# A change to a kernel

A Trainium2 kernel in Tile. Each change is traced through the code before it is run; then its result is given, and at the end why.

## The inputs

From the reference program:

~~~python
D_MODEL = 2048
BATCH = 1
SEQ = 256
DEPTH = 1
D_MIX = D_MODEL
D_SSD = D_MIX // 2
SSD_HEAD_DIM = 64
SSD_HEADS = D_SSD // SSD_HEAD_DIM
SSD_GROUPS = 2
SSD_HEADS_PER_GROUP = SSD_HEADS // SSD_GROUPS
SSD_STATE = 128
SSD_CONV = 5
SSD_CHUNK = 128
SSD_CONV_DIM = D_SSD + 2 * SSD_GROUPS * SSD_STATE
D_POOL = D_MIX - D_SSD
POOL_WINDOWS = (2, 4, 8, 16)
POOL_GROUPS = len(POOL_WINDOWS)
POOL_GROUP_DIM = D_POOL // POOL_GROUPS
D_IN_PROJ = D_SSD + SSD_CONV_DIM + 2 * SSD_HEADS + D_POOL
D_FF = 5632
FFN_CONV = 3
D_PLE = 256
EPS = 1e-6
kernel_name = "hybrid_ssd_pool_convglu_encoder_block"
F32 = jnp.float32
_drawn_inputs = setup_inputs
def setup_inputs(seed: int = 0) -> dict:
    key = jax.random.key(seed)
    ks = jax.random.split(key, 24)
    nrm = lambda k, shape, s: jax.random.normal(k, shape, F32) * s
    gain = lambda k: 1.0 + 0.02 * jax.random.normal(k, (DEPTH, D_MODEL), F32)
    dt0 = jnp.exp(jax.random.uniform(ks[6], (DEPTH, 2, SSD_HEADS), F32,
                                     np.log(1e-3).astype(np.float32), np.log(1e-1).astype(np.float32)))
    dt_bias = dt0 + jnp.log(-jnp.expm1(-dt0))
    return {
        "x": jax.random.normal(ks[0], (BATCH, SEQ, D_MODEL), F32),
        "p": jax.random.normal(ks[1], (DEPTH, BATCH, SEQ, D_PLE), F32),
        "mix_norm_pre": gain(ks[2]),
        "mix_norm_post": gain(ks[3]),
        "w_in": nrm(ks[4], (DEPTH, D_MODEL, D_IN_PROJ), D_MODEL ** -0.5),
        "ssd_conv_w": nrm(ks[5], (DEPTH, SSD_CONV, SSD_CONV_DIM), SSD_CONV ** -0.5),
        "ssd_conv_b": nrm(ks[7], (DEPTH, SSD_CONV_DIM), 0.02),
        "ssd_dt_bias": dt_bias,
        "ssd_a_log": jnp.log(jax.random.uniform(ks[8], (DEPTH, 2, SSD_HEADS), F32, 1.0, 16.0)),
        "ssd_d": 1.0 + 0.1 * jax.random.normal(ks[9], (DEPTH, SSD_HEADS), F32),
        "ssd_norm": 1.0 + 0.02 * jax.random.normal(ks[10], (DEPTH, D_SSD), F32),
        "pool_w": nrm(ks[11], (DEPTH, POOL_GROUPS, POOL_GROUP_DIM, POOL_GROUP_DIM), POOL_GROUP_DIM ** -0.5),
        "pool_scale": 1.0 + 0.1 * jax.random.normal(ks[12], (DEPTH, D_POOL), F32),
        "w_out": nrm(ks[13], (DEPTH, D_MIX, D_MODEL), D_MIX ** -0.5),
        "ffn_norm_pre": gain(ks[14]),
        "ffn_norm_post": gain(ks[15]),
        "w_ffn_up": nrm(ks[16], (DEPTH, D_MODEL, 2 * D_FF), D_MODEL ** -0.5),
        "ffn_conv_w": nrm(ks[17], (DEPTH, FFN_CONV, D_FF), FFN_CONV ** -0.5),
        "ffn_conv_b": nrm(ks[18], (DEPTH, D_FF), 0.02),
        "w_ffn_down": nrm(ks[19], (DEPTH, D_FF, D_MODEL), D_FF ** -0.5),
        "ple_norm_pre": gain(ks[20]),
        "w_ple_gate": nrm(ks[21], (DEPTH, D_MODEL, D_MODEL), D_MODEL ** -0.5),
        "w_ple": nrm(ks[22], (DEPTH, D_PLE, D_MODEL), D_PLE ** -0.5),
        "ple_norm_post": gain(ks[23]),
    }
def setup_inputs(seed=0):
    import zlib
    import numpy as np
    out = dict(_drawn_inputs(seed))
    spreads = {}
    factors = {'mix_norm_pre': 2.885,
     'mix_norm_post': 4.029,
     'ssd_conv_b': 3.502,
     'ssd_norm': 5.457,
     'ffn_norm_pre': 3.78,
     'ffn_norm_post': 18.029,
     'ffn_conv_b': 5.53,
     'ple_norm_pre': 32.761,
     'ple_norm_post': 91.025,
     'ssd_d': 25.444}
    for name, (base, spread) in spreads.items():
        noise = np.random.default_rng([zlib.crc32(name.encode()), seed]).standard_normal(out[name].shape)
        drawn = base * np.exp(spread * noise) if base else spread * noise
        out[name] = __import__('jax').numpy.asarray(drawn.astype(out[name].dtype))
    for name, factor in factors.items():
        out[name] = (out[name] * factor).astype(out[name].dtype)
    return out
~~~

## The kernel

This version passes the check below. Parts that the changes do not touch are left out, as marked.

~~~python
from contextlib import ExitStack, contextmanager, nullcontext
import numpy as np
import concourse.bacc as bacc
import concourse.bass as bass
import concourse.tile as tile
from concourse import mybir
from concourse.bass_utils import run_bass_kernel_spmd
from concourse.masks import make_identity
F32 = mybir.dt.float32
F32R = mybir.dt.float32r
AF = mybir.ActivationFunctionType
ALU = mybir.AluOpType
ORDERED = (mybir.EngineType.Activation, mybir.EngineType.DVE, mybir.EngineType.SP)
P = 128
L = 256
D = 2048
NK = D // P
DSSD = 1024
H = 16
DFF = 5632
NF = DFF // P
NPIECES = DFF // 32
DPLE = 256
WINDOWS = (2, 4, 8, 16)
EPS = 1e-6
NAMES = [
# ... lines 27 to 31 left out
V_MIX, V_SCW, V_SCB, V_SN, V_PS, V_FN = 0, 16, 76, 88, 96, 104
V_FCW, V_PN, V_FCB, V_N = 120, 252, 268, 312
def pool_matrix():
    m = np.zeros((len(WINDOWS), L, L), np.float32)
    for gi, k in enumerate(WINDOWS):
        for t in range(L):
            lo, hi = max(t - k // 2, 0), min(t + (k - k // 2), L)
            m[gi, lo:hi, t] = np.float32(1.0) / np.float32(hi - lo)
            m[gi, t, t] -= 1.0
    return m
def build(nc, a, out):
# ... lines 43 to 46 left out
    with tile.TileContext(nc) as tc, \
            tc.tile_pool(name="const", bufs=1) as cp, \
            tc.tile_pool(name="weights", bufs=1) as wp, \
            tc.tile_pool(name="pages", bufs=1) as gp, \
            tc.tile_pool(name="small", bufs=1) as sp, \
            tc.tile_pool(name="dram", bufs=1, space=bass.MemoryType.DRAM) as dp, \
            ExitStack() as early, \
            tc.tile_pool(name="pmain", bufs=6, space=bass.MemoryType.PSUM) as pm, \
            tc.tile_pool(name="pmisc", bufs=2, space=bass.MemoryType.PSUM) as pc:
        def ins(r):
            return getattr(r, "ins", r)
        def page(name, dtype=F32):
            return gp.tile([P, 2048], dtype, tag="pg", bufs=13, name=name)
        def mid(name, dtype=F32):
            return gp.tile([P, 1024], dtype, tag="mid", bufs=3, name=name)
        def tiny(name, n=2):
            return sp.tile([P, n], F32, tag="tiny", bufs=40, name=name)
        def main(name):
            return [pm.tile([P, 512], F32, tag="main", name=f"{name}_{i}") for i in range(2)]
        def misc(name):
            return pc.tile([P, 512], F32, tag="misc", name=name)
        def mm(o, lhsT, rhs, start, stop):
            last["pe"] = ins(nc.tensor.matmul(o, lhsT, rhs, start=start, stop=stop, skip_group_check=True))
        ep = early.enter_context(tc.tile_pool(name="early", bufs=1))
        mhalf = cp.tile([P, 4], F32, name="mhalf")
        nc.gpsimd.memset(mhalf, -0.5)
        ident = cp.tile([P, P], F32, name="ident")
        make_identity(nc, ident)
        r0 = wp.tile([P, 2048], F32, tag="raw", bufs=3, name="dtur0")
# ... lines 76 to 83 left out
        xt = [ep.tile([P, V_SCW + L], F32, name="xt0")] + [page(f"xt{i}") for i in (1, 2)]
        vt = cp.tile([P, V_N - V_SCW], F32, name="vt")
        small = ep.tile([P, 89 + 512], F32, name="small")
        last, sums_ = {}, {}
        def load(dst, src, ahead=False):
            with tc.issue_after(last["dma"]) if last and not ahead else nullcontext():
                return ins(nc.sync.dma_start(dst, src))
        def x_part(k):
            return xt[0][:, V_SCW:] if k == 0 else xt[1 + k // 9][:, (k - 1) % 8 * L:((k - 1) % 8 + 1) * L]
        def xload(k0, k1):
            c = ((k0 - 1) % 8) * L
            last["dma"] = load(xt[1 + k0 // 9][:, c:c + (k1 - k0) * L],
                               a["x_cols"][:, V_SCW + k0 * L:V_SCW + k1 * L])
# ... lines 97 to 100 left out
        def vec(i):
            return xt[0][:, i:i + 1] if i < V_SCW else vt[:, i - V_SCW:i - V_SCW + 1]
        spare, ready = {}, {}
        def split(name, src, nel, cuts=()):
# ... lines 105 to 108 left out
            else:
                hi = wp.tile([P, 1056], F32R, tag="whi", bufs=5, name=f"{name}h")
                lo = wp.tile([P, 1056], F32R, tag="wlo", bufs=5, name=f"{name}l")
            for c0, c1 in zip((0, *cuts), (*cuts, nel)):
                s = slice(c0, c1)
                last["act"] = ins(nc.scalar.copy(hi[:, s], src[:, s]))
                last["dve"] = ins(nc.vector.tensor_sub(lo[:, s], src[:, s], hi[:, s].bitcast(F32)))
            return hi, lo
        def raw(name, src=None):
            r = wp.tile([P, 2048], F32, tag="raw", bufs=3, name=name)
            if src is not None:
                last["dma"] = load(r, src, True)
            return r
        class Panel:
            def __init__(self, name, nk=NK):
                self.hi = [page(f"{name}h{i}", F32R) for i in range(0, nk, 8)]
                self.lo = [page(f"{name}l{i}", F32R) for i in range(0, nk, 8)]
            def __call__(self, k):
                s = slice((k % 8) * L, (k % 8 + 1) * L)
                return self.hi[k // 8][:, s], self.lo[k // 8][:, s]
        class Pairs:
            def __init__(self, name):
                self.pages = [page(f"{name}{i}", F32R) for i in range(0, NK, 4)]
            def both(self, k):
                return self.pages[k // 4][:, k % 4 * 512:(k % 4 + 1) * 512]
            def __call__(self, k):
                s = self.both(k)
                return s[:, :L], s[:, L:]
        def put(dst, src, scale):
            hi, lo = dst
            return (ins(nc.scalar.activation(hi, src, AF.Identity, scale=scale)),
                    ins(nc.vector.scalar_tensor_tensor(lo, src, scale, hi.bitcast(F32),
                                                       op0=ALU.mult, op1=ALU.subtract)))
# ... lines 142 to 144 left out
        def in_order():
            block = nc.cur_bb.bb.instructions
            seen = {i.name for i in block}
            yield
            for i in block:
                if i.name in seen or i.engine not in ORDERED:
                    continue
                if i.engine in chain:
                    tc.add_manual_dep(i, chain[i.engine].name,
                                      mybir.DependencyInfo(mybir.DependencyClass.NoSync, mybir.DependencyReason.DATA),
                                      reason="in_order")
                chain[i.engine] = i
        def aside():
            for job in (work.pop(0) if work else ()):
                job()
        def columns(acc):
            c = 0
            for o in acc:
                yield o, c
                c += o.shape[-1]
        def block_sums(name, w, c0, k, held):
            pg = []
            def fetch():
                r = page(f"{name}b{c0}_{k}")
                pg.append(r)
                load(r, w[c0 // 1024, k // 2])
            def add():
                add_blocks(pg[0])
                if held:
                    sums_[name, c0, k] = pg[0], True
            def store():
                if not held:
                    t = dp.tile([P, 2048], F32, tag=f"{name}s{c0}_{k}", bufs=1, name=f"{name}s{c0}_{k}")
                    nc.gpsimd.dma_start(t, pg[0])
                    sums_[name, c0, k] = t, False
            return fetch, add, store
        def add_blocks(r):
            v = r.rearrange("p (b c) -> p b c", b=4)
            for i, j in ((1, 0), (0, 3), (3, 1), (2, 3)):
                nc.vector.tensor_add(v[:, i], v[:, i], v[:, j])
        def seven_products(name, stage, w, k0, c0, a_, acc, alt, start, stop):
# ... lines 186 to 199 left out
            t31 = split(f"{name}c", t[:, :1024], 1024)
            for x, (wh, wl), c, o, own in (
                    ("a11", b11, 0, alt[0], True), ("a12", b2, 0, acc[0][0], False), ("a22", t42, 0, acc[1][0], False),
                    ("s4", b2, 512, acc[0][1], False), ("s2", t42, 512, alt[3], True), ("s1", t31, 512, alt[1], True),
                    ("s3", t31, 0, alt[2], True)):
                xh, xl = a_[x]
                for q, (xx, ww) in enumerate(((xh, wh), (xh, wl), (xl, wh))):
                    mm(o, xx, ww[:, c:c + 512], own and start and q == 0, own and stop and q == 2)
        def combine(name, acc, alt, cut):
            m = [mid(f"{name}v{i}") for i in range(2)]
            p1, s16, s165, s167 = (m[i // 2][:, i % 2 * 512:(i % 2 + 1) * 512] for i in range(4))
            add, sub = nc.vector.tensor_add, nc.vector.tensor_sub
            nc.scalar.copy(p1, alt[0])
            sub(s16, p1, alt[3])
            add(acc[0][0], acc[0][0], p1)
# ... lines 215 to 225 left out
        def token_major(name, w, c0, ks, get, acc, tail=1, fast=(), alt=None, sums=None, at=()):
            group, nu = [], len(ks) // 2
            for u in range(nu):
# ... lines 229 to 237 left out
                for j in range(2):
                    group.append((k0 + j, *split(f"{name}{k0}_{j}", r and r[:, j * 1024:(j + 1) * 1024], 1024)))
                if nu - tail <= u < nu - 1:
                    continue
                order = [(t, o, g, q) for t in range(2) for o in columns(acc[t]) for g in group for q in range(3)] \
                    if u == nu - 1 or u - 1 in fast[-1:] else \
                    [(t, o, g, q) for g in group for t in range(2) for q in range(3) for o in columns(acc[t])]
                for t, (o, c), (k, wh, wl), q in order:
                    xh, xl = (v[:, t * P:(t + 1) * P] for v in get(k))
                    xx, ww = ((xh, wh), (xh, wl), (xl, wh))[q]
                    c = (c + 512 * (k + 1)) % 1024
                    mm(o, xx, ww[:, c:c + o.shape[-1]], k == ks[0] and q == 0, k == ks[-1] and q == 2)
                if u - 1 in fast[-1:]:
                    combine(name, acc, alt, nu - tail == u + 1 and tail > 1)
                group = []
                aside()
            if nu in at:
                at[nu]()
        def feature_major(name, w, get, acc):
            for u in range(4):
                r = raw(f"{name}r{u}", w[u])
                for j in range(2):
                    wh, wl = split(f"{name}{u}_{j}", r[:, j * 1024:(j + 1) * 1024], 1024)
                    for kk in range(2):
                        k = 4 * u + 2 * j + kk
                        xh, xl = get(k)
                        for f in range(4):
                            s = slice(kk * 512 + f * P, kk * 512 + (f + 1) * P)
                            for q, (ww, xx) in enumerate(((wh, xh), (wh, xl), (wl, xh))):
                                mm(acc[f // 2][:, f % 2 * L:(f % 2 + 1) * L], ww[:, s], xx,
                                   k == 0 and q == 0 and f % 2 == 0, k == NK - 1 and q == 2)
                aside()
        def feature_pairs(n, part, get, acc):
            wh, wl = part
            for kk in range(4):
                k = 4 * n + kk
                for f in range(2):
                    s = slice(kk * 256 + f * P, kk * 256 + (f + 1) * P)
                    mm(acc[f], wh[:, s], get.both(k), k == 0, False)
                    mm(acc[f][:, L:], wl[:, s], get(k)[0], False, k == NK - 1)
        def total(o, acc):
            for f in range(2):
                nc.scalar.copy(o[:, f * L:(f + 1) * L], acc[f][:, L:])
                nc.vector.tensor_add(o[:, f * L:(f + 1) * L], o[:, f * L:(f + 1) * L], acc[f][:, :L])
        def rms(name, parts, scale, n=1):
            base = EPS
            for i, q in enumerate(parts):
                m = tiny(f"{name}m{i}", n)
                nc.gpsimd.tensor_scalar(m, q, scale, base, op0=ALU.mult, op1=ALU.add)
                base = m
            r = tiny(f"{name}r", n)
            nc.gpsimd.tensor_tensor(r, m, mhalf[:, :n], op=ALU.pow)
            return r
        def panel_part(name, pan, src, vcol, k0, k1):
            first = None
            for k in range(k0, k1, 2):
                ps = misc(f"{name}t{k}")
                for j in range(2):
                    for t in range(2):
                        nc.tensor.transpose(ps[:, (2 * j + t) * P:(2 * j + t + 1) * P],
                                            src[t][:, (k + j) * P:(k + j + 1) * P], ident)
                for j in range(2):
                    done = put(pan(k + j), ps[:, j * L:(j + 1) * L], vec(vcol + k + j))
                    first = first or done
            return first
        def row_rstd(name, src):
            r = []
            for t in range(2):
                q = tiny(f"{name}q{t}", 1)
                junk = page(f"{name}j{t}")
                nc.scalar.activation(junk, src[t], AF.Square, accum_out=q)
                r.append(rms(f"{name}{t}", [q], 1.0 / D))
            return r
        def along_tokens(name, r):
            rb = sp.tile([P, L], F32, tag="rb", bufs=1, name=name)
            ps = misc(f"{name}p")
            for t in range(2):
                w = mid(f"{name}w{t}")
                nc.vector.tensor_copy(w[:, :P], r[t][:, 0:1].to_broadcast([P, P]))
                mm(ps[:, t * P:(t + 1) * P], w[:, :P], ident, True, True)
            nc.vector.tensor_copy(rb, ps[:, :L])
            return rb
        def times_rows(name, acc, rb):
            o = mid(name)
            for i in range(2):
                nc.vector.tensor_tensor(o[:, i * 512:(i + 1) * 512].rearrange("p (f t) -> p f t", f=2),
                                        acc[i].rearrange("p (f t) -> p f t", f=2),
                                        rb.unsqueeze(1).to_broadcast([P, 2, L]), op=ALU.mult)
            return o
        def conv(name, acc, taps, wcol, wstep, bcol):
            cv = mid(name)
            half = taps // 2
            for f in range(4):
                o, i = cv[:, f * L:(f + 1) * L], acc[:, f * L:(f + 1) * L]
                nc.scalar.activation(o, i, AF.Identity, bias=vec(bcol + f), scale=vec(wcol + half * wstep + f))
                for j in range(taps):
                    d = j - half
                    if d == 0:
                        continue
                    lo, hi = max(0, -d), L - max(0, d)
                    nc.vector.scalar_tensor_tensor(o[:, lo:hi], i[:, lo + d:hi + d], vec(wcol + j * wstep + f),
                                                   o[:, lo:hi], op0=ALU.mult, op1=ALU.add)
            return cv
        hn = Panel("hn")
        def x_panel(k0, k1):
            for k in range(k0, k1):
                done = put(hn(k), x_part(k), vec(V_MIX + k))
            return done
        front = x_panel(0, 1)
        for u in range(0, NK, 2):
            r = [wp.tile([P, 2048], F32, tag="raw", bufs=3, name=f"dtur{u}") if u else r0, page(f"dtur{u + 1}")]
            for j in range(2):
                k = u + j
                if k == 0:
                    last["dma"] = load(r[0][:, 704:1056], w_dtu[0][:, 704:1056])
                    xload(1, 2)
                    x_panel(1, 2)
                    continue
                for c0, c1 in ((0, 704), (704, 1056)) if k == 1 else ((0, 1056),):
                    last["dma"] = load(r[j][:, c0:c1], w_dtu[k][:, c0:c1])
                if k == 1:
                    xload(2, 4)
                elif k in (3, 5, 7):
                    xload(*{3: (4, 9), 5: (9, 13), 7: (13, 16)}[k])
                elif k == 4:
                    load(vt, a["columns"][:, :V_N - V_SCW])
                elif k == 6:
                    load(small, a["columns"][:, V_N - V_SCW:])
            if u:
                x_panel(u, u + 2)
            for j in range(2):
                k = u + j
                with tc.issue_after(front[0]), tc.issue_after(front[1]):
                    wh, wl = split(f"dtu{k}", r[j][:, :1056], 1056, ((352, 704), (704,))[k] if k < 2 else ())
                if k == 8:
                    half = last["act"], last["dve"]
                def part(t, q, ns=range(3)):
                    xh, xl = (v[:, t * P:(t + 1) * P] for v in hn(k))
                    xx, ww = ((xh, wh), (xh, wl), (xl, wh))[q]
                    for n in ns:
                        o = acc2[t][:, :352] if n == 2 else acc[t][n][:, :352]
                        mm(o, xx, ww[:, n * 352:(n + 1) * 352], k == 0 and q == 0, k == NK - 1 and q == 2)
                for a_ in ([(t, q, (n,)) for n in range(3) for q in (0, 2, 1) for t in range(2)] if k == 0 else
                           [(t, q) for t in range(2) for q in range(3)]):
                    part(*a_)
        with tc.issue_after(half[0]), tc.issue_after(half[1]):
            xs_ = [page(f"x{t}") for t in range(2)]
            for t in range(2):
                load(xs_[t], x[t * P:(t + 1) * P, :])
            rx = row_rstd("rx", xs_)
            seg_w = page("seg_w", F32R)
            nc.scalar.activation(seg_w[64:], xs_[0][64:], AF.Copy, scale=0.0)
            seg_w = seg_w.rearrange("p (a q s) -> p a q s", a=4, q=4)
            seg_x = page("seg_x", F32R)
            nc.scalar.activation(seg_x[64:], xs_[0][64:], AF.Copy, scale=0.0)
            seg_x = seg_x.rearrange("p (a i l) -> p a i l", a=4, i=4)
            for a_ in range(4):
                nc.scalar.activation(seg_w[:32, a_], four[:32].unsqueeze(2).to_broadcast([32, 4, P]), AF.Copy,
                                     scale=-1.0)
                nc.scalar.copy(seg_x[32:64, a_], among[32:].unsqueeze(2).to_broadcast([32, 4, P]))
            aneg = ep.tile([P, 32], F32, name="aneg")
            nc.scalar.activation(aneg, alog, AF.Exp)
            nc.gpsimd.tensor_scalar(aneg, aneg, -1.0, None, op0=ALU.mult)
            pt = page("pt")[:, :512].rearrange("p (k t) -> p k t", k=2)
            load(pt, a["p_t"])
            pth = cp.tile([P, 2, L], F32R, name="pth")
            ptl = cp.tile([P, 2, L], F32R, name="ptl")
            nc.scalar.copy(pth, pt)
            nc.vector.tensor_sub(ptl, pt, pth.bitcast(F32))
        pmat = page("pmat")
        load(pmat, a["pool_matrix"])
        poolw = page("poolw")
        load(poolw, a["pool_w_"])
        dt = ep.tile([P, 2, 32], F32, name="dt")
        ut = page("u")
        for t in range(2):
            nc.vector.scalar_tensor_tensor(dt[:, t, :], acc[t][0][:, :32], rx[t], dtb, op0=ALU.mult, op1=ALU.add)
            nc.scalar.activation(ut[:, t * 1024:t * 1024 + 320], acc[t][0][:, 32:352], AF.Identity, scale=rx[t])
            nc.vector.tensor_scalar(ut[:, t * 1024 + 320:t * 1024 + 672], acc[t][1][:, :352], rx[t], None,
                                    op0=ALU.mult)
            nc.scalar.activation(ut[:, t * 1024 + 672:(t + 1) * 1024], acc2[t][:, :352], AF.Identity, scale=rx[t])
        rxb = along_tokens("rxb", rx)
        dtf = dt.rearrange("p t h -> p (t h)")
        e1, e2, e3 = (ep.tile([P, 64], F32, name=f"sp{i}") for i in range(3))
        nc.vector.tensor_scalar(e1, dtf, -1.0, None, op0=ALU.mult)
        nc.vector.tensor_tensor(e1, e1, dtf, op=ALU.min)
        nc.scalar.activation(e1, e1, AF.Exp)
        nc.vector.tensor_scalar(e2, e1, 2.0, None, op0=ALU.add)
        nc.vector.reciprocal(e2, e2)
        nc.vector.tensor_mul(e1, e1, e2)
        nc.vector.tensor_mul(e2, e1, e1)
        nc.vector.tensor_scalar(e3, e2, 1.0 / 15.0, None, op0=ALU.mult)
        for c in (13, 11, 9, 7, 5, 3):
            nc.vector.scalar_tensor_tensor(e3, e3, 1.0 / c, e2, op0=ALU.add, op1=ALU.mult)
        nc.vector.scalar_tensor_tensor(e3, e3, 1.0, e1, op0=ALU.add, op1=ALU.mult)
        nc.vector.tensor_scalar(e3, e3, 2.0, None, op0=ALU.mult)
        nc.vector.scalar_tensor_tensor(dtf, dtf, 0.0, e3, op0=ALU.max, op1=ALU.add)
        da = ep.tile([P, 2, 32], F32, name="da")
        da4 = ep.tile([P, 2, 2, 4, H], F32, name="da4")
        nc.vector.tensor_tensor(da, dt, aneg.unsqueeze(1).to_broadcast([P, 2, 32]), op=ALU.mult)
        for d in range(2):
            nc.vector.tensor_scalar(da4[:, :, d], da[:, :, d * H:(d + 1) * H].unsqueeze(2).to_broadcast([P, 2, 4, H]),
                                    1.0 - 2.0 * d, None, op0=ALU.mult)
        dec = ep.tile([P, 4, H], F32, name="dec")
        def decays():
            dps = misc("dps")
            for i, (m, t, d) in enumerate(((2, 0, 0), (3, 1, 1), (0, 1, 0), (1, 0, 1))):
                mm(dps[:, i * H:(i + 1) * H], mask[:, m, :], da[:, t, d * H:(d + 1) * H], True, True)
            nc.scalar.activation(dec.rearrange("p a h -> p (a h)"), dps[:, :64], AF.Exp)
            for d in range(2):
                nc.gpsimd.tensor_mul(dec[:, d, :], dec[:, d, :], dt[:, d, d * H:(d + 1) * H])
        ee = [page(f"E{t}") for t in range(2)]
        def seg_sums():
            cps = misc("cps")
            for a_ in range(4):
                mm(cps[:64, a_ * P:(a_ + 1) * P], da4[:, a_ // 2, a_ % 2].rearrange("p r h -> p (r h)"),
                   mask[:, 3 * (a_ % 2), :], True, True)
            hi, c = page("seg_h", F32R)[:64, :512], page("seg_c")[:64, :512]
            nc.scalar.copy(hi, cps[:64, :])
            nc.vector.scalar_tensor_tensor(c, hi.bitcast(F32), low, cps[:64, :], op0=ALU.mult, op1=ALU.add)
            c4 = c.rearrange("p (a l) -> p a l", a=4)
            for i in range(4):
                nc.scalar.activation(seg_x[:32, :, i, :], c4[:32], AF.Copy, scale=among[:32, i:i + 1])
            for i in range(4):
                nc.scalar.activation(seg_w[32:64, :, i, :], c4[32:], AF.Copy, scale=four[32:, i:i + 1])
        def seg(i):
            t, q = divmod(i, 4)
            ps = [misc(f"seg{i}{d}") for d in range(2)]
            for d in range(2):
                mm(ps[d], seg_w[:, 2 * t + d, q], seg_x[:, 2 * t + d].rearrange("p i l -> p (i l)"), True, True)
            e = ee[t][:, q * 512:(q + 1) * 512]
            nc.scalar.copy(e, ps[0])
            nc.vector.tensor_tensor(e, ps[1], e, op=ALU.min)
            nc.scalar.activation(e, e, AF.Exp)
        cat = Panel.__new__(Panel)
        cat.hi, cat.lo = [None, page("cath1", F32R)], [None, page("catl1", F32R)]
        mixt = page("mixt")
        def pool_mix(g):
            ps = misc(f"mx{g}")
            for c in range(2):
                for s, (t0, t1) in enumerate(((0, P + 8), (P - 8, L))):
                    mm(ps[:, c * L + t0:c * L + t1],
                       ut[:, s * 1024 + g * 256 + c * P:s * 1024 + g * 256 + (c + 1) * P],
                       pmat[:, (2 * g + s) * L + t0:(2 * g + s) * L + t1], s == 0, s == 1)
            nc.vector.tensor_copy(mixt[:, g * 512:(g + 1) * 512], ps)
        def pool_map(g):
            ps = misc(f"pw{g}")
            for d in range(2):
                for c in range(2):
                    mm(ps[:, d * L:(d + 1) * L], poolw[:, (2 * g + c) * 256 + d * P:(2 * g + c) * 256 + (d + 1) * P],
                       mixt[:, (2 * g + c) * L:(2 * g + c + 1) * L], c == 0, c == 1)
            for d in range(2):
                put(cat(8 + 2 * g + d), ps[:, d * L:(d + 1) * L], vec(V_PS + 2 * g + d))
        cbm = page("cbm")[:, :1536].rearrange("p (m g s l) -> p m g s l", m=3, g=2, s=2)
        xs = page("xs")
        def cb(cv, g):
            ps = misc(f"cb{g}")
            for s in range(2):
                mm(ps[:, s * L:(s + 1) * L], cv[:, g * L + s * P:g * L + (s + 1) * P],
                   cv[:, (2 + g) * L:(3 + g) * L], True, True)
            for s in range(2):
                dg = ps[:, s * L + s * P:s * L + (s + 1) * P]
                og = ps[:, s * L + (1 - s) * P:s * L + (2 - s) * P]
                for d in range(2):
                    nc.vector.scalar_tensor_tensor(cbm[:, d, g, s, :], dg, 0.25, mask[:, d, :],
                                                   op0=ALU.mult, op1=ALU.mult)
                nc.scalar.activation(cbm[:, 2, g, s, :], og, AF.Copy, scale=0.25)
        def xs_turn(cv, slab):
            for t in range(2):
                ps = misc(f"xt{slab}{t}")
                for f in range(4):
                    nc.tensor.transpose(ps[:, f * P:(f + 1) * P], cv[:, f * L + t * P:f * L + (t + 1) * P], ident)
                nc.scalar.activation(xs[:, t * 1024 + slab * 512:t * 1024 + (slab + 1) * 512], ps, AF.Copy, scale=0.5)
        def xbc(slab):
            acc = main(f"xbc{slab}")
            feature_major(f"xb{slab}", w_xbc[slab], hn, acc)
            sc = times_rows(f"xr{slab}", acc, rxb)
            cv = conv(f"cv{slab}", sc, 5, V_SCW + 4 * slab, 12, V_SCB + 4 * slab)
            th = mid(f"th{slab}")
            nc.scalar.activation(th, cv, AF.Tanh, scale=0.5)
            nc.vector.scalar_tensor_tensor(cv, th, 1.0, cv, op0=ALU.add, op1=ALU.mult)
            return cv
        def weigh(t, g):
            w = mid(f"w{t}{g}")
            for h in range(8):
                nc.scalar.activation(w[:, h * P:(h + 1) * P], cbm[:, 1, g, t, :], AF.Identity,
                                     scale=dt[:, t, H + 8 * g + h:H + 8 * g + h + 1])
            for h in range(8):
                nc.vector.scalar_tensor_tensor(w[:, h * P:(h + 1) * P], cbm[:, 0, g, t, :],
                                               dt[:, t, 8 * g + h:8 * g + h + 1], w[:, h * P:(h + 1) * P],
                                               op0=ALU.mult, op1=ALU.add)
            es = ee[t][:, g * 1024:(g + 1) * 1024]
            nc.vector.tensor_mul(es, es, w)
        def by_head(ap_, n=H):
            return ap_.rearrange("p (h c) -> p h c", h=n)
        def far(t):
            xd[t] = page(f"xd{t}")[:, :1024]
            nc.vector.tensor_tensor(by_head(xd[t]), by_head(xs[:, t * 1024:(t + 1) * 1024]),
                                    dec[:, t, :].unsqueeze(2).to_broadcast([P, H, 64]), op=ALU.mult)
        def skip(t):
            nc.vector.tensor_tensor(by_head(y[:, t * 1024:(t + 1) * 1024]), by_head(xs[:, t * 1024:(t + 1) * 1024]),
                                    dsk.unsqueeze(2).to_broadcast([P, H, 64]), op=ALU.mult)
        def mix(t, g):
            c0 = t * 1024 + g * 512
            s = 1 - t
            po = misc(f"yo{t}{g}")
            with tc.issue_after(last["pe"]):
                mm(po, cbm[:, 2, g, s, :], xd[s][:, g * 512:(g + 1) * 512], True, True)
            tm = mid(f"ym{t}{g}")[:, :512]
            nc.vector.tensor_tensor(by_head(tm, 8), by_head(po, 8),
                                    dec[:, 2 + s, 8 * g:8 * g + 8].unsqueeze(2).to_broadcast([P, 8, 64]), op=ALU.mult)
            nc.vector.tensor_add(y[:, c0:c0 + 512], y[:, c0:c0 + 512], tm)
            pd = misc(f"yd{t}{g}")
            for h in range(8):
                mm(pd[:, h * 64:(h + 1) * 64], ee[t][:, (8 * g + h) * P:(8 * g + h + 1) * P],
                   xs[:, c0 + h * 64:c0 + (h + 1) * 64], True, True)
            nc.vector.tensor_add(y[:, c0:c0 + 512], y[:, c0:c0 + 512], pd)
        def job(f, *args):
            return lambda: f(*args)
        xd = {}
        work.extend([
            [],
            [job(pool_mix, 0), job(pool_mix, 1)],
            [job(pool_mix, 2), job(pool_mix, 3), job(decays), job(seg_sums)],
            [],
        ])
        bc = xbc(2)
        work.extend([
            [job(seg, 0), job(seg, 1), job(pool_map, 0), job(pool_map, 1)],
            [job(cb, bc, 0), job(cb, bc, 1), job(seg, 2), job(seg, 3)],
            [job(seg, 4), job(weigh, 0, 0), job(pool_map, 2)],
            [job(seg, 5), job(pool_map, 3)],
        ])
        xa = xbc(0)
        work.extend([
            [job(seg, 6)],
            [job(seg, 7), job(weigh, 0, 1)],
            [job(xs_turn, xa, 0)],
            [],
        ])
        xb = xbc(1)
        y = page("y")
        work.extend([
            [],
            [],
            [job(weigh, 1, 0)],
            [job(xs_turn, xb, 1), job(weigh, 1, 1)],
            [job(far, 1), job(skip, 0), job(far, 0), job(skip, 1)],
            [job(mix, 0, 0)],
            [job(mix, 0, 1), job(mix, 1, 0)],
            [job(mix, 1, 1)],
        ])
        zacc = [main(f"z{t}") for t in range(2)]
        token_major("z", w_z, 0, list(range(NK)), hn, zacc)
        assert not work
        zt = page("zt")
        rz = [tiny(f"rz{t}", 3) for t in range(2)]
        for t in range(2):
            nc.gpsimd.tensor_scalar(rz[t][:, 0:1], rx[t], 0.5, None, op0=ALU.mult)
            nc.gpsimd.tensor_mul(rz[t][:, 1:2], rz[t][:, 0:1], rz[t][:, 0:1])
            nc.gpsimd.tensor_scalar(rz[t][:, 1:2], rz[t][:, 1:2], 2.0 / DSSD, None, op0=ALU.mult)
            zs = zt[:, t * 1024:(t + 1) * 1024]
            ys = y[:, t * 1024:(t + 1) * 1024]
            ss = tiny(f"ss{t}")
            for g in range(2):
                yg = ys[:, g * 512:(g + 1) * 512]
                zg = zs[:, g * 512:(g + 1) * 512]
                nc.scalar.activation(zg, zacc[t][g], AF.Tanh, scale=rz[t][:, 0:1])
                nc.vector.scalar_tensor_tensor(zg, zg, 1.0, zacc[t][g], op0=ALU.add, op1=ALU.mult)
                nc.vector.tensor_mul(yg, yg, zg)
                nc.scalar.activation(zg, yg, AF.Square, accum_out=ss[:, g:g + 1])
            r = rms(f"yn{t}", [ss], rz[t][:, 1:2], n=2)
            nc.gpsimd.tensor_scalar(r, r, rz[t][:, 0:1], None, op0=ALU.mult)
            for g in range(2):
                yg = ys[:, g * 512:(g + 1) * 512]
                nc.vector.tensor_scalar(yg, yg, r[:, g:g + 1], None, op0=ALU.mult)
        cat.hi[0], cat.lo[0] = page("cath0", F32R), page("catl0", F32R)
        def y_turn(k):
            ps = misc(f"yt{k}")
            for j in range(2):
                for t in range(2):
                    nc.tensor.transpose(ps[:, (2 * j + t) * P:(2 * j + t + 1) * P],
                                        y[:, t * 1024 + (k + j) * P:t * 1024 + (k + j + 1) * P], ident)
            for j in range(2):
                put(cat(k + j), ps[:, j * L:(j + 1) * L], vec(V_SN + k + j))
        work.extend([[], [], [job(y_turn, 0), job(y_turn, 2)], [job(y_turn, 4), job(y_turn, 6)]])
        def gload(name, src):
            g = cp.tile([P, D], F32, tag="gain", name=name)
            load(g, src.partition_broadcast(P))
            return g
        def pair_sums(name, s, o, a11, a21, a12, a22):
            s1, s2, s3, s4 = (s[:, i * P:(i + 1) * P] for i in range(4))
            nc.vector.tensor_sub(s1, a22, a21)
            nc.vector.tensor_sub(s3, a11, a21)
            nc.vector.tensor_add(s2, s1, a11)
            nc.vector.tensor_sub(s4, a12, s2)
            nc.scalar.copy(o[:, :512], s[:, :512])
            nc.vector.tensor_sub(o[:, 512:], s[:, :512], o[:, :512].bitcast(F32))
            return sums_in(o)
        def sums_in(o):
            return {f"s{i + 1}": (o[:, i * P:(i + 1) * P], o[:, 512 + i * P:512 + (i + 1) * P]) for i in range(4)}
        class Sums:
            def __init__(self, name, pan):
                self.name, self.pan, self.pages, self.got = name, pan, [], {}
            def __call__(self, k):
                if k not in self.got:
                    n = len(self.got)
                    if n % 2 == 0:
                        self.pages.append(page(f"{self.name}p{k}", F32R))
                    s = mid(f"{self.name}s{k}")
                    c = slice((k % 8) * L, (k % 8 + 2) * L)
                    v = s[:, 512:]
                    nc.vector.tensor_add(v, self.pan.hi[k // 8][:, c].bitcast(F32), self.pan.lo[k // 8][:, c].bitcast(F32))
                    self.got[k] = pair_sums(f"{self.name}{k}", s, self.pages[-1][:, n % 2 * 1024:(n % 2 + 1) * 1024],
                                            *(v[:, i * P:(i + 1) * P] for i in range(4)))
                (h1, l1), (h2, l2) = self.pan(k), self.pan(k + 1)
                return dict(self.got[k], a11=(h1[:, :P], l1[:, :P]), a12=(h2[:, :P], l2[:, :P]),
                            a22=(h2[:, P:], l2[:, P:]))
        def sublayer(name, w, ks, get, gain, h, vnext, panel=Panel, fast=((), ()), sums=None, at=(), row=None):
            mg = [page(f"{name}m{t}") for t in range(2)]
            sq = [[], []]
            for half in range(2):
                alt = main(f"{name}s{half}") if fast[half] and half == 0 else []
                acc = [main(f"{name}a{half}{t}") for t in range(2)]
                if fast[half]:
                    alt += main(f"{name}s{half}") if half else []
                token_major(f"{name}{half}", w, half * 1024, ks, get, acc, 1, fast[half], alt, sums, at if half else ())
                for t in range(2):
                    for n in range(2):
                        q = tiny(f"{name}q{t}{half}{n}", 1)
                        junk = sp.tile([P, 512], F32, tag="junk", bufs=1, name=f"{name}j{t}{half}{n}")
                        c = slice(half * 1024 + n * 512, half * 1024 + (n + 1) * 512)
                        b = acc[t][n]
                        if row:
# ... lines 672 to 679 left out
            for c in range(4):
                s = slice(c * 512, (c + 1) * 512)
                for t in range(2):
                    nc.vector.scalar_tensor_tensor(h[t][:, s], mg[t][:, s], r[t], h[t][:, s],
# ... lines 684 to 686 left out
        def ple(half):
            pl = page(f"pl{half}")
            acc = [main(f"ple{half}{t}") for t in range(2)]
            token_major(f"ple{half}", w_ple, half * 1024, [0, 1], lambda k: (pth[:, k, :], ptl[:, k, :]), acc)
            for t in range(2):
                for n in range(2):
                    nc.scalar.activation(pl[:, t * 1024 + n * 512:t * 1024 + (n + 1) * 512], acc[t][n],
                                         AF.Copy, scale=0.5)
            return pl
        early.close()
        lp = early.enter_context(tc.tile_pool(name="late", bufs=1))
# ... lines 698 to 704 left out
        def norms_row():
            rb = sp.tile([P, L], F32, tag="rb", bufs=1, name="rfb")
            ps = misc("rfbp")
            w = sp.tile([P, 512], F32, tag="junk", bufs=1, name="rfbw")
            def spread():
                for t in range(2):
                    nc.vector.tensor_copy(w[:, t * P:(t + 1) * P], rf[t][:, 0:1].to_broadcast([P, P]))
            def turn():
                with tc.issue_after(last["pe"]):
                    for t in range(2):
                        mm(ps[:, t * P:(t + 1) * P], w[:, t * P:(t + 1) * P], ident, True, True)
            def take():
                nc.vector.tensor_copy(rb, ps[:, :L])
                slab["rfb"] = rb
            return spread, turn, take
        h_kept = []
        for t in range(2):
            h_kept.append(dp.tile([P, D], F32, tag=f"h{t}", bufs=1, name=f"h_kept{t}"))
        pl_kept = dp.tile([P, D], F32, tag="pl", bufs=1, name="pl_kept")
# ... lines 724 to 731 left out
        jobs_at[6].append(lambda: load(pl_kept, pl[0]))
        for i, w_ in enumerate(which[2:] + which[:2]):
            fetch, add, store = block_sums(*w_, i >= len(which) - 2)
            n = 46 * i // 10 + 4
# ... lines 736 to 738 left out
        def hid_part(k):
            return hid[k // 8][:, (k % 8) * L:(k % 8 + 2) * L]
        early_hs = {}
        def hid_split(k):
            t = lp.tile([P, 1024], F32R, tag="hs", bufs=2, name=f"hs{k}")
            nc.scalar.copy(t[:, :512], hid_part(k))
            nc.vector.tensor_sub(t[:, 512:], hid_part(k), t[:, :512].bitcast(F32))
            return t
        def first_hs(k):
            early_hs[k] = hid_split(k)
        def hid_sums_of(k, s, o):
            return pair_sums(f"he{k}", s, o, *(hid_part(k)[:, i * P:(i + 1) * P] for i in range(4)))
        def hid_sums_jobs(k):
            o = []
            def make():
                o.append(lp.tile([P, 1024], F32R, tag="hs", bufs=2, name=f"he{k}"))
                hid_sums_of(k, o[0][:, 512:].bitcast(F32), o[0])
            def store():
                kept[k] = dp.tile([P, 1024], F32, tag=f"hsum{k}", bufs=1, name=f"hsum{k}")
                nc.gpsimd.dma_start(kept[k], o[0].bitcast(F32))
            return make, store
# ... lines 760 to 765 left out
        def next_part():
            n = len(parts)
            if n < NPIECES:
                s, v, i = blocks[n // 4]
                name = f"u{'gv'[v]}{s}{i}"
                if n % 2 == 0:
                    slab["raw"] = raw(f"{name}r{n // 2 % 2}", w_up[v, s, i, n // 2 % 2])
                parts.append(split(f"{name}{n // 2 % 2}_{n % 2}", slab["raw"][:, n % 2 * 1024:(n % 2 + 1) * 1024], 1024))
        def gate_out(s, i, acc):
            if i == 0:
                slab[s] = mid(f"gr{s}"), mid(f"fc{s}"), mid(f"ft{s}")
            o = slab[s][0][:, i * 512:(i + 1) * 512]
            total(o, acc)
            if s or i:
                gate_norm(s, i)
        def gate_norm(s, i):
            v = slab[s][0][:, i * 512:(i + 1) * 512].rearrange("p (f t) -> p f t", f=2)
            nc.vector.tensor_tensor(v, v, slab["rfb"].unsqueeze(1).to_broadcast([P, 2, L]), op=ALU.mult)
        def gate_conv(s, i):
            v, c, l = (m[:, i * 512:(i + 1) * 512].rearrange("p (f t) -> p f t", f=2) for m in slab[s])
            for f in range(2):
                w = V_FCW + 4 * s + 2 * i + f
                nc.scalar.activation(c[:, f], v[:, f], AF.Identity, bias=vec(V_FCB + 4 * s + 2 * i + f), scale=vec(w + NF))
                nc.scalar.activation(l[:, f], v[:, f], AF.Copy, scale=vec(w))
                nc.scalar.activation(v[:, f], v[:, f], AF.Copy, scale=vec(w + 2 * NF))
            nc.vector.tensor_add(c[:, :, 1:], c[:, :, 1:], l[:, :, :L - 1])
            nc.vector.tensor_add(c[:, :, :L - 1], c[:, :, :L - 1], v[:, :, 1:])
        def gelu(s, i):
            g = slab[s][1][:, i * 512:(i + 1) * 512]
            nc.scalar.activation(g, g, AF.Gelu_apprx_tanh)
        def value_out(s, i, acc):
            if s % 2 == i == 0:
                hid.append(page(f"hid{s // 2}"))
            c0 = (s % 2) * 1024 + i * 512
            hd = hid[s // 2][:, c0:c0 + 512]
            total(hd, acc)
            nc.vector.tensor_mul(hd, hd, slab[s][1][:, i * 512:(i + 1) * 512])
        row = norms_row()
        with in_order():
            for _ in range(5):
                next_part()
            for n in range(NPIECES):
# ... lines 808 to 822 left out
                elif n in (6, 7):
                    (gelu if n == 7 else gate_conv)(0, 0)
                elif n >= 8 and n % 4 < 2 and blocks[n // 4 - 1][1] == 0:
                    (gelu if n % 4 else gate_conv)(blocks[n // 4 - 1][0], blocks[n // 4 - 1][2])
                for job in jobs_at[n]:
                    job()
        cur = {}
        def get_hid(k):
            if k % 2 == 0:
                cur["t"] = early_hs.pop(k, None) or hid_split(k)
            o = (k % 2) * L
            return cur["t"][:, o:o + L], cur["t"][:, 512 + o:512 + o + L]
        hcache = {}
        def hid_get(k):
            if k not in hcache:
                hcache.clear()
                k0 = k - k % 2
                hcache[k0], hcache[k0 + 1] = get_hid(k0), get_hid(k0 + 1)
            return hcache[k]
        def hid_sums(k):
            (h1, l1), (h2, l2) = get_hid(k), get_hid(k + 1)
            o = mid(f"hd{k}", F32R)
            if k in kept:
                nc.gpsimd.dma_start(o.bitcast(F32), kept[k])
                d = sums_in(o)
            else:
                d = hid_sums_of(k, sp.tile([P, 512], F32, tag="junk", bufs=1, name=f"hs{k}"), o)
            return dict(d, a11=(h1[:, :P], l1[:, :P]), a12=(h2[:, :P], l2[:, :P]), a22=(h2[:, P:], l2[:, P:]))
        def ple_parts():
            r = raw("ple1r0", w_ple[1, 0])
            for j in range(2):
                ready[f"ple10_{j}"] = split(f"ple10_{j}", r[:, j * 1024:(j + 1) * 1024], 1024)
        def back():
            for t in range(2):
                h[t] = page(f"hb{t}")
                last["dma"] = load(h[t], h_kept[t])
        def first():
            r, hi, lo = page("gtf"), page("gtfh", F32R), page("gtfl", F32R)
            last["dma"] = load(r, w_gate[0, 0])
            for j in range(2):
                c = slice(j * 1024, (j + 1) * 1024)
                spare[f"gt00_{j}"] = hi[:, c], lo[:, c]
                ready[f"gt00_{j}"] = split(f"gt00_{j}", r[:, c], 1024)
# ... lines 866 to 877 left out
        half_up = cp.tile([P, 1], F32, name="half_up")
        nc.gpsimd.memset(half_up, 0.5)
        def rest_of(o):
            base = EPS * D
            for n, q in enumerate(sq[1]):
                m = tiny(f"go1m{n}", 1)
                nc.gpsimd.tensor_scalar(m, q, 1.0, base, op0=ALU.mult, op1=ALU.add)
                base = m
            nc.gpsimd.tensor_tensor(o, m, half_up, op=ALU.pow)
        def finish(t):
            if t:
                r = tiny("go1r", 1)
                nc.gpsimd.tensor_tensor(r, sq[t][-1], mhalf[:, :1], op=ALU.pow)
                s = slice(512)
                dg = mid("godg")[:, :P]
                nc.scalar.activation(dg, ident, AF.Copy, scale=r)
                mm(last_ps, dg, vg[t][:, s], False, True)
                o = mid("goo")[:, :512]
                nc.scalar.copy(o, last_ps)
                nc.scalar.dma_start(out[t * P:(t + 1) * P, s], o)
            else:
                r = rms("go0", sq[t], 1.0 / D)
            for c in range(t, 4):
                s = slice(c * 512, (c + 1) * 512)
                nc.vector.scalar_tensor_tensor(vg[t][:, s], vg[t][:, s], r, h[t][:, s],
                                               op0=ALU.mult, op1=ALU.add)
                nc.sync.dma_start(out[t * P:(t + 1) * P, s], vg[t][:, s])
        hps = Sums("ps", hp)
        for half in range(2):
            alt = [] if half else main(f"gts{half}")
# ... lines 908 to 916 left out
            for t in range(2):
                for n, (o, c0) in enumerate(columns(acc[t])):
                    c1 = c0 + o.shape[-1]
                    c = slice(half * 1024 + c0, half * 1024 + c1)
                    th = mid(f"gth{half}{t}{n}")
                    v = th[:, :c1 - c0]
                    end = half == t == 1 and c1 == 1024
                    if end:
                        rest_of(th[:, c1 - c0:c1 - c0 + 1])
# ... lines 926 to 936 left out
                if half == 1:
                    if t == 0:
                        last_ps = misc("gof")
                        mm(last_ps, ident, h[1][:, :512], True, False)
                    finish(t)
def laid_out(a):
    def cols(*vs):
        return np.concatenate([v.reshape(-1, P).T for v in vs], axis=1)
    def tiles(w, nk, nc):
        k, c = w.shape
        return w.reshape(k // P // nk, nk, P, c // nc, nc).transpose(3, 0, 2, 1, 4).reshape(c // nc, k // P // nk, P, nk * nc)
    def pairs(w):
        r = tiles(w, 2, 1024)
        return np.concatenate([r[..., 512:1024], r[..., :512], r[..., 1024:]], axis=-1)
# ... lines 951 to 971 left out
def masks():
    j = np.arange(P)[:, None]
    l = np.arange(P)[None, :]
    return np.stack([j <= l, j >= l, j > l, j < l]).astype(np.float32)
def head_rows():
    p = np.arange(P)[:, None]
    i = np.arange(4)[None, :]
    return np.concatenate([-((p // 16) % 2), p % 4 == i, -1.0 * (p % 16 // 4 == i)], axis=1).astype(np.float32)
def constants():
    return {"pool_matrix": pool_matrix().reshape(8, P, L).transpose(1, 0, 2).reshape(P, 8 * L)}
def kernel(**inputs):
# ... lines 983 to 990 left out
    aps = {n: nc.dram_tensor(n, v.shape, mybir.dt.from_np(v.dtype), kind="ExternalInput").ap()
           for n, v in arrays.items()}
    out = nc.dram_tensor("out", (1, L, D), F32, kind="ExternalOutput").ap()
# ... lines 994 to 997 left out
~~~

## The check

Each version is built for the chip and then run in the instruction-level simulator with its race detector on. The run must end, and the outputs must be finite and agree with the reference within bounds. A version can fail by a data race, a semaphore race, a deadlock, NaN or inf, wrong values, a read of memory that it has not written, or a refusal by the build. The simulator fills memory that was never written with NaN and refuses most reads of bytes that still belong to an earlier tile. Tile gives a tile its slot at its first write; tiles of one tag take their slots in the order in which the code first writes them, while other ready work may be reordered; a deadlock over slots is found when the kernel is built.

## Change 1, to the kernel above

~~~diff
--- before.py
+++ after.py
@@ -408,6 +408,11 @@
         load(pmat, a["pool_matrix"])
         poolw = page("poolw")
         load(poolw, a["pool_w_"])
+        pwh, pwl = page("pwh", F32R), page("pwl", F32R)
+        def pool_split(i):
+            c = slice(i * 1024, (i + 1) * 1024)
+            nc.scalar.copy(pwh[:, c], poolw[:, c])
+            nc.vector.tensor_sub(pwl[:, c], poolw[:, c], pwh[:, c].bitcast(F32))
         dt = ep.tile([P, 2, 32], F32, name="dt")
         ut = page("u")
         for t in range(2):
@@ -471,7 +476,7 @@
             nc.scalar.activation(e, e, AF.Exp)
         cat = Panel.__new__(Panel)
         cat.hi, cat.lo = [None, page("cath1", F32R)], [None, page("catl1", F32R)]
-        mixt = page("mixt")
+        mixh, mixl = page("mixh", F32R), page("mixl", F32R)
         def pool_mix(g):
             ps = misc(f"mx{g}")
             for c in range(2):
@@ -479,13 +484,17 @@
                     mm(ps[:, c * L + t0:c * L + t1],
                        ut[:, s * 1024 + g * 256 + c * P:s * 1024 + g * 256 + (c + 1) * P],
                        pmat[:, (2 * g + s) * L + t0:(2 * g + s) * L + t1], s == 0, s == 1)
-            nc.vector.tensor_copy(mixt[:, g * 512:(g + 1) * 512], ps)
+            c = slice(g * 512, (g + 1) * 512)
+            nc.scalar.copy(mixh[:, c], ps)
+            nc.vector.tensor_sub(mixl[:, c], ps, mixh[:, c].bitcast(F32))
         def pool_map(g):
             ps = misc(f"pw{g}")
             for d in range(2):
                 for c in range(2):
-                    mm(ps[:, d * L:(d + 1) * L], poolw[:, (2 * g + c) * 256 + d * P:(2 * g + c) * 256 + (d + 1) * P],
-                       mixt[:, (2 * g + c) * L:(2 * g + c + 1) * L], c == 0, c == 1)
+                    wh, wl = (v[:, (2 * g + c) * 256 + d * P:(2 * g + c) * 256 + (d + 1) * P] for v in (pwh, pwl))
+                    xh, xl = (v[:, (2 * g + c) * L:(2 * g + c + 1) * L] for v in (mixh, mixl))
+                    for q, (ww, xx) in enumerate(((wh, xh), (wh, xl), (wl, xh))):
+                        mm(ps[:, d * L:(d + 1) * L], ww, xx, d == 0 and c == 0 and q == 0, c == 1 and q == 2)
             for d in range(2):
                 put(cat(8 + 2 * g + d), ps[:, d * L:(d + 1) * L], vec(V_PS + 2 * g + d))
         cbm = page("cbm")[:, :1536].rearrange("p (m g s l) -> p m g s l", m=3, g=2, s=2)
@@ -559,7 +568,7 @@
             [],
             [job(pool_mix, 0), job(pool_mix, 1)],
             [job(pool_mix, 2), job(pool_mix, 3), job(decays), job(seg_sums)],
-            [],
+            [job(pool_split, 0), job(pool_split, 1)],
         ])
         bc = xbc(2)
         work.extend([
~~~

### Trace

1. The diff, hunk by hunk.
 - Hunk 1 adds pages `pwh`, `pwl` (F32R, tag "pg") and `pool_split(i)`, which writes columns i*1024 to (i+1)*1024 of both from `poolw`.
 - Hunk 2 replaces page `mixt` by `mixh`, `mixl` (F32R, tag "pg").
 - Hunk 3 makes `pool_mix` write a high and a low half from PSUM, and `pool_map` issue three products per (d, c) into one "misc" bank, with start only at d = 0, c = 0, q = 0.
 - Hunk 4 puts `pool_split` 0 and 1 in the fourth job list, run during `xbc(2)`.

2. Operands of `pool_split`. `nc.scalar.copy(pwh[:, c], poolw[:, c])` and the subtraction on the Vector engine both go SBUF to SBUF. For i = 0 the columns are 0 to 1023, for i = 1 they are 1024 to 2047, so the 2048-wide page is covered. `poolw` is written by `load(poolw, a["pool_w_"])` before. The subtraction reads `pwh` after the ScalarE write, through the same tile, so Tile orders it. All operands start at partition 0, so the two SBUF inputs share a quadrant. Legal.

3. Operands of `pool_mix`. ScalarE reads `ps` and writes `mixh`; VectorE subtracts with one PSUM input, `ps`, and one SBUF input, `mixh`. The Trainium skill's PSUM page allows VectorE at most one PSUM tensor input, and there is one. The two engines reading one bank are ordered by the dependence through `mixh`. Columns g*512 to (g+1)*512 for g = 0..3 fill the page.

4. Does the single start in `pool_map` lose or add stale sums? For d = 0, c = 0, q = 0 the start clears the bits of the whole bank on all four quadrants. Columns 0 to 255 then accumulate five more products. For d = 1, c = 0, q = 0 there is no start, the bits of columns 256 to 511 are clear, and the product overwrites; five more add. This is the idiom on the skill's PSUM page: start only on the first matmul of the bank, disjoint columns. The weight slice for g = 3, c = 1, d = 1 is 7*256 + 128 = 1920 to 2048, and the moving slice is 7*256 = 1792 to 2048. Both are in range. The dropped low-by-low term is small. The values are sound.

5. Are `pwh`, `pwl` written before use? Jobs run once per u in `feature_major`, four per slab. During `xbc(2)`: u = 0 nothing; u = 1 `pool_mix` 0, 1; u = 2 `pool_mix` 2, 3, `decays`, `seg_sums`; u = 3 `pool_split` 0, 1. `pool_map` 0 comes at u = 0 of `xbc(0)`. The writes precede the reads.

6. Do the pages still fit in `bufs=13`? Slots are taken at first write and held to the last access. Entering `xbc(2)`, these are live: four `hn` pages (used until the z product), `seg_w`, `seg_x`, `pmat`, `poolw`, `ut`: 9. The pages `xt1`, `xt2`, the odd `dtur`, `x0`, `x1`, the junk pages and `pt` have no later reader.
 - u = 1: `mixh`, `mixl` make 11.
 - u = 2: after `pool_mix` 3, `pmat` and `ut` can go: 9. `seg_h` and `seg_c` make 11 and then go: 9. Even if they come before the release, the peak is 13.
 - u = 3: `pwh`, `pwl` make 11; `poolw` goes after its last split: 10.

7. The next slab, `xbc(0)`.
 - u = 0: `seg` 0 first writes `ee[0]` (11). `pool_map` 0 writes `cat(8)`, hence `cath1` and `catl1` (13). All 13 slots are held: `hn` x4, `seg_w`, `seg_x`, `mixh`, `mixl`, `pwh`, `pwl`, `E0`, `cath1`, `catl1`.
 - u = 1: `cb(bc, 0)` first writes `cbm` with `nc.vector.scalar_tensor_tensor(cbm[:, d, g, s, :], dg, 0.25, mask[:, d, :], ...)`. This is a 14th page.

8. Which of the 13 can be released before that write? `hn` is read by the rest of `xbc(0)`, by `xbc(1)` and by z. `seg_w` and `seg_x` are read by `seg` 2 to 7, all later. `E0` is read by `weigh` and `mix`. `cath1` and `catl1` are written by `pool_map` 2 and 3 and are read later by the output projection (its consumer lines are partly left out, but `pool_map` 2 and 3 alone keep them live here). `mixh`, `mixl`, `pwh`, `pwl` are read by `pool_map` 2 at u = 2 and `pool_map` 3 at u = 3.

9. Could the scheduler move `pool_map` 2 and 3 ahead, since they first write no page? Each needs a "misc" PSUM tile, and that tag has two slots, first written in code order. The order here is `cb0`, `cb1`, `seg20`, `seg21`, `seg30`, `seg31`, `seg40`, `seg41`, `pw2`. The readers of `cb0` write `cbm`, so `cb0` is not released without the `cbm` slot; `cb1` takes the other slot and its readers write `cbm` too. Thus `seg20` gets no slot, nor does `pw2` behind it. The same blocks `seg` 2 to 7, which hold `seg_w` and `seg_x`. The cycle is closed: `cbm` waits for a page, every page that could go, `hn` apart, waits for a later "misc" tile, and the "misc" tiles wait for `cbm`; z, the last reader of `hn`, needs "main" tiles that `xbc(0)` holds until `xr0` is written on "mid", behind `w00`, which reads `cbm`.

10. Check of the count against the passing code. There `mixt` and `poolw` stand where `mixh`, `mixl`, `pwh`, `pwl` now stand, giving 11 at the same point. `cbm` makes 12 and `E1` at `seg` 4 makes 13, exactly `bufs=13`; `pool_map` 3 then frees two before `xs`. So the old peak was full, and two more lasting pages exceed it. Hidden lines could only add held pages to this count, since every one of the 13 is held by a printed later access.

11. Weighing. Arithmetic, PSUM flags, operand legality and write-before-read all close. The slot shortage at `cbm` holds on every order that the tag rules permit, because the two "misc" slots, and for `hn` the "main" and "mid" slots, prevent reordering around it. No value is ever compared, since slot allocation is found stuck when the kernel is built. The forecast is a deadlock over page slots.

Verdict before the run: it deadlocks (chance of passing: 4 in 100).

### Result

The version deadlocked.

~~~text
DeadlockException: Deadlock detected!
Tile cbm_647 (needed by I-1136, InstTensorScalarPtr from kernel.py::511) is waiting for a slot of tag 'pg' of pool 'pages' (bufs=13); all of that tag's slots are held by E0_641, cath1_643, catl1_644, hnh0_118, hnh8_119, hnl0_120, hnl8_121, mixh_645, mixl_646, pwh_594, pwl_595, seg_w_569, seg_x_571.
Tile seg20_1151 (needed by I-1153, InstMatmult from kernel.py::69) is waiting for a slot of tag 'misc' of pool 'pmisc' (bufs=2); all of that tag's slots are held by cb0_1133, cb1_1142.
Tile z4_1h_1758 (needed by I-1760, InstTensorCopy from kernel.py::114) is waiting for a slot of tag 'whi' of pool 'weights' (bufs=5); all of that tag's slots are held by z0_0h_1686, z0_1h_1690, z2_0h_1720, z2_1h_1724, z4_0h_1754.
Tile z1_0_1682 (needed by I-1700, InstMatmult from kernel.py::69) is waiting for a slot of tag 'main' of pool 'pmain' (bufs=6); all of that tag's slots are held by xbc0_0_967, xbc0_1_968, xbc1_0_1374, xbc1_1_1375, z0_0_1680, z0_1_1681.
Tile zr10_1908 (needed by I-1909, InstDMACopy from kernel.py::90) is waiting for a slot of tag 'raw' of pool 'weights' (bufs=3); all of that tag's slots are held by zr4_1752, zr6_1804, zr8_1868.
If the tiles on a line above must be live at the same time, raise bufs= for their tag or give some of them another tag.
  line 1003, in kernel: build(nc, aps, out)
  line 47, in build: with tile.TileContext(nc) as tc, \
~~~

## Trying a fix

Steps 7 to 9 found this: `cbm_647` lacks one of the 13 `pg` slots, and `cb0_1133` and `cb1_1142` block `seg20_1151` on `misc`. All four `pool_map` calls must precede `cb`, so that the mix and weight halves free four pages first.

~~~diff
--- before.py
+++ after.py
@@ -573,8 +573,8 @@
         bc = xbc(2)
         work.extend([
-            [job(seg, 0), job(seg, 1), job(pool_map, 0), job(pool_map, 1)],
+            [job(seg, 0), job(seg, 1)] + [job(pool_map, g) for g in range(4)],
             [job(cb, bc, 0), job(cb, bc, 1), job(seg, 2), job(seg, 3)],
-            [job(seg, 4), job(weigh, 0, 0), job(pool_map, 2)],
-            [job(seg, 5), job(pool_map, 3)],
+            [job(seg, 4), job(weigh, 0, 0)],
+            [job(seg, 5)],
         ])
         xa = xbc(0)
~~~

At u = 0 of `xbc(0)`, `E0`, `cath1` and `catl1` bring the count to exactly 13. After `pool_map` 3 the four pool pages go, leaving 9; `cbm` and `E1` make 11. `seg_w` and `seg_x` go after `seg` 7, and `xs` makes at most 12. The "misc" tiles `pw2` and `pw3` now stand before `cb0`. The remaining risk is the exact fit at 13 and a later fault hidden by the deadlock; both look small. Chance of passing: 90 in 100.

The patched version passed the check.

The run confirms that all pages fit: four `pool_map` calls at u = 0 release `mixh`, `mixl`, `pwh` and `pwl` before `cbm` needs a slot. It was not run on a chip. The patch cures the fault for the check and keeps the whole change, but gives up spreading `pool_map` 2 and 3 over later steps. The "must precede `cb`" of the try is too strict: any change that leaves `cbm` a slot at its first write, such as more slots for the tag or one held page fewer, would also open this cycle.

## Why change 1 failed

The rule comes from the check's description: a slot is taken at the first write, and tiles of one tag are first written in code order. So `pool_map` 2 and 3 could not pass `cb` on "misc". Before the change the lines were protected by the page count: only `mixt` and `poolw` were held in their place, so `cbm` was the twelfth page and `E1` the thirteenth.

On a chip. The build stops while the instructions are being ordered, so no program exists and nothing reaches a chip.

The trace in hindsight. The forecast was right. Steps 7 to 9 decided it, and they hold: 13 holders at `cbm`, and "misc" closed behind `cb0` and `cb1`. Recounts agree with the trace: 9 pages entering `xbc(2)` and 13 at `cath1` and `catl1`. The doubt of step 9, whether `pool_map` 2 could come forward by reordering, is settled by the message, which shows `seg20_1151`, ahead of `pw2` on "misc", without a slot; the patched version brings it forward in the code instead. Step 8 noted left-out consumers of `cath1` and `catl1` but rested on the printed writes of `pool_map` 2 and 3. The accumulation with a single start, judged sound in step 4, is unchanged in the patched version, which passed.

To carry over. When a change adds long-lived tiles to a full tag, list the holders at each later first write, and check whether the reader that would free one itself needs a slot, of this tag or of any other, that is not released until that write has been made.
